# Start-up phase: splitting the constants load, per-block token-load semaphores, and a new order of modulation pieces, transposes and early projection on PE and DVE

A Trainium2 kernel in raw Bass, reviewed for correctness before it was run.

## The reference

~~~python
import jax, jax.numpy as jnp
from jax import lax
import numpy as np
D_MODEL = 2048
BATCH = 1
SEQ = 256
DEPTH = 1
GRID_W = 64
CTX_LEN = 256
F_WIDTH = D_MODEL // 2
F_GROUPS = 4
F_GW = F_WIDTH // F_GROUPS
M_HEADS = 8
M_WIDTH = D_MODEL // 2
M_DV = M_WIDTH // M_HEADS
M_DK = M_DV // 2
QK_WIDTH = 2 * M_HEADS * M_DK
N_GATES = 4 * M_HEADS
PROJ_WIDTH = F_WIDTH + QK_WIDTH + M_WIDTH + M_WIDTH + N_GATES
MIX_WIDTH = F_WIDTH + M_WIDTH
CHUNK = 64
CONV_K = 3
N_KEYS = 128
N_EXPERTS = N_KEYS * N_KEYS
PEER_HEADS = 8
PEER_TOPK = 16
PEER_QDIM = 256
PEER_BLOCK = 128
N_MOD = 6
EPS = 1e-6
kernel_name = 'hybrid_fnet_mlstm_peer_dit'
def rmsnorm(x, g):
    xf = x.astype(jnp.float32)
    y = xf * lax.rsqrt(jnp.mean(xf * xf, axis=-1, keepdims=True) + EPS)
    return (y * g.astype(jnp.float32)).astype(x.dtype)
def modulate(h, shift, scale):
    return h * (1 + scale) + shift
def split_proj(p, b_gate):
    o1 = F_WIDTH
    o2 = o1 + QK_WIDTH
    o3 = o2 + M_WIDTH
    o4 = o3 + M_WIDTH
    return p[..., :o1], p[..., o1:o2], p[..., o2:o3], p[..., o3:o4], p[..., o4:] + b_gate
def fourier_mix(u, g):
    B_, T, _ = u.shape
    uf = u.astype(jnp.float32).reshape(B_, T, F_GROUPS, F_GW)
    y = jnp.fft.fft2(uf, axes=(1, 3), norm='ortho').real
    return rmsnorm(y, g.reshape(F_GROUPS, F_GW)).reshape(B_, T, F_WIDTH).astype(u.dtype)
def conv_latent(u, w, rows):
    B_ = u.shape[0]
    img = u.reshape(B_, rows, GRID_W, QK_WIDTH)
    y = lax.conv_general_dilated(img, w[:, :, None, :].astype(u.dtype), (1, 1), 'SAME',
                                 dimension_numbers=('NHWC', 'HWIO', 'NHWC'),
                                 feature_group_count=QK_WIDTH)
    return y.reshape(u.shape)
def conv_context(u, w):
    y = lax.conv_general_dilated(u, w[CONV_K // 2][:, None, :].astype(u.dtype), (1,), 'SAME',
                                 dimension_numbers=('NWC', 'WIO', 'NWC'),
                                 feature_group_count=QK_WIDTH)
    return y
def mlstm_chunkwise(q, k, v, ig, lf, state):
    B_, H_, T, dk = q.shape
    dv = v.shape[-1]
    nc = T // CHUNK
    q = q.reshape(B_, H_, nc, CHUNK, dk)
    k = k.reshape(B_, H_, nc, CHUNK, dk)
    v = v.reshape(B_, H_, nc, CHUNK, dv)
    ig = ig.reshape(B_, H_, nc, CHUNK)
    lf = lf.reshape(B_, H_, nc, CHUNK)
    b = jnp.cumsum(lf, axis=-1)
    b_end = b[..., -1]
    a = b_end[..., None] - b + ig
    m_loc = jnp.max(a, axis=-1)
    kw = k * jnp.exp(a - m_loc[..., None])[..., None]
    C_chunk = jnp.einsum('bhcsk,bhcsv->bhckv', kw, v)
    n_chunk = jnp.sum(kw, axis=3)
    def step(carry, inp):
        C, n, m = carry
        Cc, ncnk, mc, be = inp
        m_new = jnp.maximum(be + m, mc)
        f_old = jnp.exp(be + m - m_new)
        f_new = jnp.exp(mc - m_new)
        C_new = f_old[..., None, None] * C + f_new[..., None, None] * Cc
        n_new = f_old[..., None] * n + f_new[..., None] * ncnk
        return (C_new, n_new, m_new), (C, n, m)
    xs = (jnp.moveaxis(C_chunk, 2, 0), jnp.moveaxis(n_chunk, 2, 0),
          jnp.moveaxis(m_loc, 2, 0), jnp.moveaxis(b_end, 2, 0))
    final, (C_prev, n_prev, m_prev) = lax.scan(step, state, xs)
    C_prev = jnp.moveaxis(C_prev, 0, 2)
    n_prev = jnp.moveaxis(n_prev, 0, 2)
    m_prev = jnp.moveaxis(m_prev, 0, 2)
    tri = jnp.tril(jnp.ones((CHUNK, CHUNK), dtype=bool))
    D = jnp.where(tri, b[..., :, None] - b[..., None, :] + ig[..., None, :], -jnp.inf)
    g = b + m_prev[..., None]
    m_j = jnp.maximum(g, jnp.max(D, axis=-1))
    S = jnp.einsum('bhcjk,bhcsk->bhcjs', q, k) * jnp.exp(D - m_j[..., None])
    inter = jnp.exp(g - m_j)
    num = inter[..., None] * jnp.einsum('bhcjk,bhckv->bhcjv', q, C_prev) + jnp.einsum('bhcjs,bhcsv->bhcjv', S, v)
    den = inter * jnp.einsum('bhcjk,bhck->bhcj', q, n_prev) + jnp.sum(S, axis=-1)
    h = num / jnp.maximum(jnp.abs(den), jnp.exp(-m_j))[..., None]
    return h.reshape(B_, H_, T, dv), final
def mlstm_mix(qk, v, o, gates, g, states):
    B_, T, _ = qk.shape
    heads = lambda t, d: t.astype(jnp.float32).reshape(B_, T, M_HEADS, d).transpose(0, 2, 1, 3)
    q = heads(qk[..., :QK_WIDTH // 2], M_DK)
    k = heads(qk[..., QK_WIDTH // 2:], M_DK) * (M_DK ** -0.5)
    vh = heads(v, M_DV)
    gt = gates.astype(jnp.float32).reshape(B_, T, 4, M_HEADS).transpose(2, 0, 3, 1)
    h_f, st_f = mlstm_chunkwise(q, k, vh, gt[0], jax.nn.log_sigmoid(gt[1]), states[0])
    rev = lambda t: jnp.flip(t, axis=2)
    h_b, st_b = mlstm_chunkwise(rev(q), rev(k), rev(vh), rev(gt[2]),
                                rev(jax.nn.log_sigmoid(gt[3])), states[1])
    h = (h_f + rev(h_b)).transpose(0, 2, 1, 3)
    h = rmsnorm(h, g.reshape(M_HEADS, M_DV)).reshape(B_, T, M_WIDTH)
    y = h * jax.nn.sigmoid(o.astype(jnp.float32))
    return y.astype(v.dtype), (st_f, st_b)
def peer(h, w_query, sub_keys, expert_u, expert_v):
    shape = h.shape
    blocks = h.reshape(-1, PEER_BLOCK, D_MODEL)
    def block(xb):
        q = (xb @ w_query).reshape(PEER_BLOCK, PEER_HEADS, 2, PEER_QDIM // 2)
        s = jnp.einsum('thpd,hpnd->thpn', q, sub_keys)
        sv, si = lax.top_k(s, PEER_TOPK)
        cand = (sv[:, :, 0, :, None] + sv[:, :, 1, None, :]).reshape(PEER_BLOCK, PEER_HEADS, PEER_TOPK * PEER_TOPK)
        cidx = (si[:, :, 0, :, None] * N_KEYS + si[:, :, 1, None, :]).reshape(PEER_BLOCK, PEER_HEADS, PEER_TOPK * PEER_TOPK)
        top_s, pos = lax.top_k(cand, PEER_TOPK)
        idx = jnp.take_along_axis(cidx, pos, axis=-1)
        gate = jax.nn.softmax(top_s.astype(jnp.float32), axis=-1)
        act = jax.nn.gelu(jnp.einsum('thkd,td->thk', expert_u[idx], xb).astype(jnp.float32))
        return jnp.einsum('thk,thkd->td', (gate * act).astype(xb.dtype), expert_v[idx])
    return lax.map(block, blocks).reshape(shape)
def setup_inputs(seed: int = 0) -> dict:
    key = jax.random.key(seed)
    ks = jax.random.split(key, 20)
    nrm = lambda k, shape, s: jax.random.normal(k, shape, jnp.float32) * s
    L, D = DEPTH, D_MODEL
    f_bias = jnp.linspace(3.0, 6.0, M_HEADS, dtype=jnp.float32)
    i_bias = jnp.zeros((M_HEADS,), jnp.float32)
    gate_base = jnp.concatenate([i_bias, f_bias, i_bias, f_bias])
    return {
        'x': nrm(ks[0], (BATCH, SEQ, D), 1.0),
        'c': nrm(ks[1], (BATCH, D), 1.0),
        'ctx': nrm(ks[2], (BATCH, CTX_LEN, D), 1.0),
        'c_ctx': nrm(ks[3], (D,), 1.0),
        'w_mod': nrm(ks[4], (L, D, N_MOD * D), 0.5 * D ** -0.5),
        'b_mod': nrm(ks[5], (L, N_MOD * D), 0.02),
        'g_norm_mix': 1.0 + nrm(ks[6], (L, D), 0.02),
        'g_norm_ffn': 1.0 + nrm(ks[7], (L, D), 0.02),
        'w_in': nrm(ks[8], (L, D, PROJ_WIDTH), D ** -0.5),
        'b_gate': gate_base + nrm(ks[9], (L, N_GATES), 0.1),
        'conv_qk': nrm(ks[10], (L, CONV_K, CONV_K, QK_WIDTH), 1.0 / CONV_K),
        'g_fourier': 1.0 + nrm(ks[11], (L, F_WIDTH), 0.02),
        'g_mlstm': 1.0 + nrm(ks[12], (L, M_WIDTH), 0.02),
        'w_out': nrm(ks[13], (L, MIX_WIDTH, D), MIX_WIDTH ** -0.5),
        'w_query': nrm(ks[14], (L, D, PEER_HEADS * PEER_QDIM), D ** -0.5),
        'sub_keys': nrm(ks[15], (L, PEER_HEADS, 2, N_KEYS, PEER_QDIM // 2), (PEER_QDIM // 2) ** -0.5),
        'expert_u': nrm(ks[16], (L, N_EXPERTS, D), D ** -0.5),
        'expert_v': nrm(ks[17], (L, N_EXPERTS, D), 1.0),
        'g_final': 1.0 + nrm(ks[18], (D,), 0.02),
    }
def reference(x, c, ctx, c_ctx, w_mod, b_mod, g_norm_mix, g_norm_ffn, w_in, b_gate, conv_qk,
              g_fourier, g_mlstm, w_out, w_query, sub_keys, expert_u, expert_v, g_final):
    B_, T, _ = x.shape
    rows = T // GRID_W
    zero = (jnp.zeros((B_, M_HEADS, M_DK, M_DV), jnp.float32),
            jnp.zeros((B_, M_HEADS, M_DK), jnp.float32),
            jnp.zeros((B_, M_HEADS), jnp.float32))
    for l in range(DEPTH):
        last = l == DEPTH - 1
        mod = jax.nn.silu(c) @ w_mod[l] + b_mod[l]
        mod_c = jax.nn.silu(c_ctx) @ w_mod[l] + b_mod[l]
        sh1, sc1, ga1, sh2, sc2, ga2 = jnp.split(mod[:, None, :], N_MOD, axis=-1)
        csh1, csc1, cga1, csh2, csc2, cga2 = jnp.split(mod_c, N_MOD)
        pc = modulate(rmsnorm(ctx, g_norm_mix[l]), csh1, csc1) @ w_in[l]
        four_c, qk_c, v_c, o_c, gates_c = split_proj(pc, b_gate[l])
        qk_c = jax.nn.silu(conv_context(qk_c, conv_qk[l]))
        y_mc, ctx_states = mlstm_mix(qk_c, v_c, o_c, gates_c, g_mlstm[l], (zero, zero))
        p = modulate(rmsnorm(x, g_norm_mix[l]), sh1, sc1) @ w_in[l]
        four, qk, v, o, gates = split_proj(p, b_gate[l])
        qk = jax.nn.silu(conv_latent(qk, conv_qk[l], rows))
        y_m, _ = mlstm_mix(qk, v, o, gates, g_mlstm[l], ctx_states)
        y = jnp.concatenate([fourier_mix(four, g_fourier[l]), y_m], axis=-1) @ w_out[l]
        x = x + ga1 * y
        h2 = modulate(rmsnorm(x, g_norm_ffn[l]), sh2, sc2)
        x = x + ga2 * peer(h2, w_query[l], sub_keys[l], expert_u[l], expert_v[l])
        if not last:
            yc = jnp.concatenate([fourier_mix(four_c, g_fourier[l]), y_mc], axis=-1) @ w_out[l]
            ctx = ctx + cga1 * yc
            hc2 = modulate(rmsnorm(ctx, g_norm_ffn[l]), csh2, csc2)
            ctx = ctx + cga2 * peer(hc2, w_query[l], sub_keys[l], expert_u[l], expert_v[l])
    return rmsnorm(x, g_final)
_drawn_inputs = setup_inputs
def setup_inputs(seed=0):
    import zlib
    import numpy as np
    out = dict(_drawn_inputs(seed))
    spreads = {}
    factors = {'g_norm_mix': 3.939,
     'g_fourier': 46.945,
     'g_mlstm': 74.277,
     'g_final': 23.292,
     'g_norm_ffn': 12.7}
    for name, (base, spread) in spreads.items():
        noise = np.random.default_rng([zlib.crc32(name.encode()), seed]).standard_normal(out[name].shape)
        drawn = base * np.exp(spread * noise) if base else spread * noise
        out[name] = __import__('jax').numpy.asarray(drawn.astype(out[name].dtype))
    for name, factor in factors.items():
        out[name] = (out[name] * factor).astype(out[name].dtype)
    return out
~~~

## The kernel before

This version passed the check below.

Parts that the change does not touch are left out, as marked.

~~~python
from contextlib import ExitStack
import numpy as np
import concourse.bass as bass
from concourse import mybir
from concourse.alu_op_type import AluOpType as ALU
F32 = mybir.dt.float32
U32 = mybir.dt.uint32
ACT = mybir.ActivationFunctionType
AX_X = mybir.AxisListType.X
P = 128
D = 2048
KB = D // P
T = 256
TB = T // P
GRID_W = 64
ROWS = T // GRID_W
CH = 512
KH = KB // 2
FW = D // 2
FG = 4
GW = FW // FG
MH = 8
DV = 128
DK = 64
EPS = 1e-6
PH = 8
NK = 128
TOPK = 16
FAR = -1e30
LOWEST = -3e38
HALF = T // 2 + 1
SINES = T // 2 - 1
SCORE_BANKS = ((0, 1), (2, 7))
FN_BANKS = ((5, 6), (0, 1))
ROW_SUM_BEHIND = [20, 31]
SPREAD_ORDER = (0, 1, 2, 3)
RANKS = TB * PH * TOPK
BLOCK_RANKS = PH * TOPK
EARLY_SLOTS = (4, 7, 8, 6) * 5
MIDDLE_SLOTS = (2, 3, 0, 1, 4, 7, 8, 6)
LATE_SLOTS = (2, 3, 0, 1, 4, 6, 5)
FIRST_SLOTS = EARLY_SLOTS + 2 * MIDDLE_SLOTS
LEAD = 40
FIRST_V = 9
LAG = 4
U_SLOTS, V_SLOTS = 9, 7
CLOSING = 24
SOFT_FIRST = 3
SOFT_AT = {16: 3, 36: 4, 60: 5} | {g * TOPK + 3: g + 1 for g in range(5, TB * PH - 1)}
NORM_AT = {52: 3, 64: 4, 77: 5} | {g * TOPK + TOPK // 2: g + 1 for g in range(5, TB * PH - 1)}
Y_BLOCKS = [*range(KB // 2, KB), *range(KB // 2)]
Y_BANKS = (3, 4, 5, 6, 3, 4, 5, 6, 4, 5, 6, 3, 4, 5, 6, 3)
Y_BEFORE = (None, None, None, None, 0, 1, 2, 3, 7, None, None, 6, 8, 9, 10, 11)
HALVES = (1, 0)
KEY_BANKS = (0, 1, 4, 5)
H2T_BANKS = ((4, 5, 6, 7), (4, 5, 4, 5))
PICK_STEPS = 14
ROWS_SPREAD_AT = (84, 92)
C_ID = 0
C_DFT = C_ID + P
C_MASK = C_DFT + 2 * CH
C_IOTA = C_MASK + 2 * P
C_ONE = C_IOTA + 16
C_EPS = C_ONE + 32
C_ZERO = C_EPS + 1
C_SEL = C_ZERO + P
C_GATE = C_SEL + 2
C_ALL = C_GATE + 104
V_C = 0
V_B = 32
V_G = 64
V_CONV = 80
V_ALL = V_CONV + 72
W_IN_CHUNKS = [3, 2, 4, 5, 6, 7, 0, 1]
GATE_ROWS = [0, 64, 32, 96]
NG = 104
MODB = 16
MODB_SCAN, MODB_LATE = 8, 12
QUARTERS, MODA_K = 4, KB // 4
MODA_BANKS = (0, 5)
X_BANK = 6
# ... lines 82 to 86 left out
U_BEFORE = [max((p for p in range(r) if u_slot(p) == u_slot(r)), default=None) for r in range(RANKS)]
U_LOADS = [sum(u_slot(p) == u_slot(r) for p in range(r + 1)) for r in range(RANKS)]
def constants():
    c = np.zeros((P, C_ALL), np.float32)
    c[:, C_ID:C_ID + P] = np.eye(P)
    for b in range(2):
# ... lines 93 to 97 left out
    c[:, C_MASK + P:C_MASK + 2 * P] = np.where(s >= j, 0.0, FAR)
    c[:, C_IOTA:C_IOTA + 16] = np.arange(16)
    c[:, C_ONE:C_ONE + 32] = 1.0
    c[:, C_EPS] = EPS
# ... lines 102 to 108 left out
def build(nc, x, c, ctx, c_ctx, w_mod, b_mod, g_norm_mix, g_norm_ffn, w_in, b_gate, conv_qk,
          g_fourier, g_mlstm, w_out, w_query, sub_keys, expert_u, expert_v, g_final, consts, out):
    with ExitStack() as stack:
        def sb(name, shape, dt=F32):
            return stack.enter_context(nc.sbuf_tensor(name, shape, dt))
        def sem(name):
            return stack.enter_context(nc.semaphore(name))
        ps = stack.enter_context(nc.psum_tensor("ps", [P, 8, CH], F32))
        ring = sb("ring", [P, 8, D])
        A = sb("A", [P, TB, D])
        B = sb("B", [P, TB, D])
        H = sb("H", [P, KB, CH])
        KT = sb("KT", [P, 4, 2 * T])
        QT = sb("QT", [P, 4, T])
        VX = sb("VX", [P, 4, MH, DV + 1])
        modrow = sb("modrow", [P, D])
        gy = sb("gy", [P, D])
        K = sb("K", [P, C_ALL])
# ... lines 127 to 148 left out
        W = [ringf[:, i * KH * CH:(i + 1) * KH * CH].rearrange("p (k n) -> p k n", k=KH)
             for i in range(4)]
        WA = [ringf[:, i * KH * CH:(i + 1) * KH * CH].rearrange("p (k n) -> p k n", k=MODA_K)
# ... lines 152 to 155 left out
        WO = [halves_of(W[1]), halves_of(W[0]),
# ... lines 157 to 163 left out
        WE = [KT[:], *(t.rearrange("p (k n) -> p k n", k=4) for t in (
# ... lines 165 to 181 left out
        h2T = yT
        keys_raw = gy[:].rearrange("p (h n) -> p h n", h=2 * PH)
        keysT = modrow[:].rearrange("p (h n) -> p h n", h=2 * PH)
        sc = Hf[:, 4096:8192]
        xtmp = QTf[:, 0:2 * CH]
        cand, work, grids = QTf[:, 256:512], QTf[:, 512:768], QTf[:, 256:768]
        siu, pos, half = (QTf[:, a:z].bitcast(U32) for a, z in ((768, 800), (800, 816), (816, 848)))
        halff, sv, si = QTf[:, 0:32], QTf[:, 848:880], QTf[:, 880:912]
        top, sel, eflt = QTf[:, 912:928], QTf[:, 928:960], QTf[:, 960:976]
        topd, dots, wgt, act_t, soft = (VXf[:, D + 256 * i:D + 256 * (i + 1)] for i in range(5))
        sums = VXf[:, D + 1280:D + 1296]
        qtok = flat(acc)[:, 2 * CH:3 * CH].rearrange("p (h t) -> p h t", h=2)
        eidx = flat(acc)[:, 0:256].bitcast(U32)
        u_rows = [*(ring[:, 4 + i, :] for i in range(4)), VXf[:, 0:D],
                  qh[:].rearrange("p a b t -> p (a b t)"), gwork[:], gy[:], KTf[:, 0:D]]
        v_rows = [*(ring[:, i, :] for i in range(4)), Hf[:, 0:D], Hf[:, D:2 * D], modrow[:]]
        diag = wgf[:, 0:4 * P].rearrange("p (s n) -> p s n", s=4)
        mb = qh[:].rearrange("p a b t -> p (a b t)").rearrange("p (s d t) -> p s d t", s=4, d=2)
        neg_dram = nc.dram_tensor("neg_rows", (2, MH, T), F32, kind="Internal").ap()
        mod_dram = nc.dram_tensor("mod_rows", (4, D), F32, kind="Internal").ap()
        names = """ym_ready picked pick_step ld_id ld_const ld_we ld_c ld_rows ld_x ld_ctx ld_wg ld_bg ld_gy ld_bm
        ld_x2 ld_gffn st_mod ld_ga1 ld_sc2 ld_sh2 rows_psum rows_spread ld_keys ld_gfin bg_zero silu_c vec_psum vec_ready vecz_zero vecz_ready moda_free
        modcol_psum mod_ready ssq std rstd xn_ready xT_psum ht_act ht_dve w_free m_free row_sum
        row_free proj_free gate_parts_psum gate_parts_ready gates_psum abs_ready ln_ready thr_in st_neg thr_ready u_ready uT_psum
        uT_ready kconv qconv k_ready q_ready ones_v fn1_done fn1_free fn2_done fn2_free s_done
        diag_in exp_done p_done num_done num_free y_ready yT_psum yT_ready
        g2_ready hsq fn_sines fn_squares out_free x1_ready ssq2 std2 h2_ready h2T_psum h2T_ready keys_psum
        keys_ready q_free out_tb0 qtok_psum qtok_ready qT_psum qT_ready score_psum score_ready u_free pair_free
        diag_ready exp_ready soft_ready bank_done ssq3 std3 final_ready stored dve act""".split()
        S = {n: sem(n) for n in names}
        w_ld = [sem(f"w_ld{i}") for i in range(2)]
        o_ld = [sem(f"o_ld{i}") for i in range(3)]
        m_ld = [sem(f"m_ld{i}") for i in range(2)]
        q_ld = [sem(f"q_ld{i}") for i in range(2)]
        mb_ld = [sem(f"mb_ld{i}") for i in range(4)]
        a_ld = [sem(f"a_ld{i}") for i in range(4)]
        u_ld = [sem(f"u_ld{i}") for i in range(U_SLOTS)]
        v_ld = [sem(f"v_ld{i}") for i in range(V_SLOTS)]
        def chain(engine, name):
            count = [0]
            def link(ins):
# ... lines 223 to 226 left out
        def dve_chain(engine):
            def steps(n):
                count = [0]
                def step(ins):
                    count[0] += 1
                    assert count[0] <= PICK_STEPS
                    ins.then_inc(S["pick_step"], 1)
                    engine.wait_ge(S["pick_step"], n * PICK_STEPS + count[0])
                return step
            return steps
        block = stack.enter_context(nc.Block())
        @block.sync
        def _(sp):
            sp.dma_start(ident, consts[:, C_ID:C_ID + P]).then_inc(S["ld_id"], 16)
            def load(piece, src, kh, n0):
                sp.dma_start(W[piece % 2], src[kh * KH * P:(kh + 1) * KH * P, n0].rearrange(
                    "(k p) n -> p k n", p=P)).then_inc(w_ld[piece % 2], 16)
            wm, wi = w_mod[0], w_in[0]
            def load_moda(piece):
                q, part = piece // 4, piece % 4
                if piece >= 4:
                    sp.wait_ge(S["w_free"], piece - 3)
                k0 = part * MODA_K * P
                for a in range(2):
                    n0 = a * D + q * CH
                    sp.dma_start(WA[part][:, :, a * CH:(a + 1) * CH], wm[k0:k0 + MODA_K * P, n0:n0 + CH
                                                                         ].rearrange(
                        "(k p) n -> p k n", p=P)).then_inc(a_ld[part], 16)
            def load_early(q):
                c0 = W_IN_CHUNKS[0] * CH
                sp.dma_start(WE[q], wi[4 * q * P:4 * (q + 1) * P, c0:c0 + CH].rearrange(
                    "(k p) n -> p k n", p=P)).then_inc(S["ld_we"], 16)
            load_moda(0)
            load_moda(1)
            sp.dma_start(K[:, P:C_ALL], consts[:, P:C_ALL]).then_inc(S["ld_const"], 16)
            blocks = [(B, ctx, "ld_ctx", 0), (B, ctx, "ld_ctx", 1), (A, x, "ld_x", 0), (A, x, "ld_x", 1)]
            for n, (tile, src, loaded, b) in enumerate(blocks, 2):
                sp.dma_start(tile[:, b, :], src[0, b * P:(b + 1) * P, :]).then_inc(S[loaded], 16)
                if n < 4:
                    load_moda(n)
            load_early(0)
            for q in range(1, QUARTERS):
                for part in range(4):
                    load_moda(4 * q + part)
                load_early(q)
            for i, n in enumerate(W_IN_CHUNKS[1:], 1):
                for kh in range(2):
                    sp.wait_ge(S["w_free"], 16 + 2 * i + kh - 1 if i > 1 else 13 + kh)
                    load(kh, wi, kh, bass.ds(n * CH, CH))
            sp.wait_ge(S["w_free"], 32)
            for piece in range(8):
                n, kh = piece // 2, HALVES[piece % 2]
                if piece == 2:
                    sp.wait_ge(S["num_done"], 4 * MH)
                if piece >= 3:
                    sp.wait_ge(S["w_free"], 32 + piece - 2)
                for i in range(2):
                    k0 = (kh * KH + 4 * i) * P
                    sp.dma_start(WO[piece % 3][i], w_out[0][k0:k0 + 4 * P, n * CH:(n + 1) * CH].rearrange(
                        "(k p) n -> p k n", p=P)).then_inc(o_ld[piece % 3], 16)
            def load_query(n, kh):
                base, loaded = (2, q_ld) if n % 2 == 0 else (0, w_ld)
                sp.dma_start(W[base + kh], w_query[0][kh * KH * P:(kh + 1) * KH * P,
                                                      n * CH:(n + 1) * CH].rearrange(
                    "(k p) n -> p k n", p=P)).then_inc(loaded[kh], 16)
            for kh in range(2):
                sp.wait_ge(S["m_free"], 2 * (MODB - 1) + kh + 1)
                load_query(0, kh)
            for n in range(1, 4):
                for i, kh in enumerate(HALVES):
                    sp.wait_ge(S["w_free"], 36 + 2 * n + i + 1)
                    load_query(n, kh)
            for b in range(TB):
                if b == 0:
                    sp.wait_ge(S["pair_free"], RANKS - 2)
                for n in range(4):
                    sp.wait_ge(S["final_ready"], 4 * b + n + 1)
                    part = slice(n * CH, (n + 1) * CH)
                    sp.dma_start(out[0, b * P:(b + 1) * P, part], B[:, b, part]
                                 ).then_inc(S["stored"], 16)
            sp.wait_ge(S["stored"], 16 * 4 * TB)
        @block.gpsimd
        def _(pool):
            nc.gpsimd.memset(bg[:], 0.0).then_inc(S["bg_zero"], 1)
            nc.gpsimd.memset(modrow[:], 0.0).then_inc(S["bg_zero"], 1)
            pool.wait_ge(S["bg_zero"], 2)
            pool.wait_ge(S["w_free"], 2)
            gates0 = 8 * CH
            pool.dma_start(wg[:], w_in[0][:, gates0:gates0 + 4 * MH].rearrange(
                "(k p) n -> p k n", p=P)).then_inc(S["ld_wg"], 16)
            for g, r in enumerate(GATE_ROWS):
                pool.dma_start(bg[r:r + MH, :], b_gate[0:1, g * MH:(g + 1) * MH].rearrange(
                    "a n -> n a")).then_inc(S["ld_bg"], 16)
            for j in range(4):
                pool.dma_start(modrow[32 * j:32 * j + 1, :].rearrange("a (r c) -> a r c", r=4),
                               b_mod[0:1, 2 * D:6 * D].rearrange("a (r j c) -> a j r c", r=4, j=4)[:, j]
                               ).then_inc(S["ld_bm"], 16)
            pool.wait_ge(S["w_free"], 16)
            wm = w_mod[0]
            def load(m, kh):
                pool.dma_start(W[2 + kh], wm[kh * KH * P:(kh + 1) * KH * P,
                                             bass.ds(m * CH + 2 * D, CH)].rearrange(
                    "(k p) n -> p k n", p=P)).then_inc(m_ld[kh], 16)
            for kh in range(2):
                load(0, kh)
            def load_from(m0, m1):
                with pool.Fori(m0, m1) as m:
# ... lines 334 to 336 left out
            load_from(1, MODB_SCAN + 1)
            pool.wait_ge(S["w_free"], 18)
            pool.dma_start(gy[:, 0:FW], g_fourier.to_broadcast([P, FW])).then_inc(S["ld_gy"], 16)
            pool.dma_start(gy[:, FW:D], g_mlstm.to_broadcast([P, FW])).then_inc(S["ld_gy"], 16)
            load_from(MODB_SCAN + 1, MODB_LATE)
            def store_row(r):
                pool.dma_start(mod_dram[r:r + 1, :].rearrange("a (j c) -> (a j) c", j=4),
                               modrow[0:P:32, r * CH:(r + 1) * CH]).then_inc(S["st_mod"], 16)
            def spread(r, dst, loaded):
                store_row(r)
                pool.wait_ge(S["st_mod"], 16 * (SPREAD_ORDER.index(r) + 1))
                pool.dma_start(dst, mod_dram[r:r + 1, :].to_broadcast([P, D])
                               ).then_inc(S[loaded], 16)
            pool.wait_ge(S["row_free"], 2)
            pool.wait_ge(S["w_free"], 32)
            spread(0, ga1, "ld_ga1")
            pool.wait_ge(S["num_done"], 4 * MH)
# ... lines 354 to 356 left out
            load_from(MODB_LATE, MODB_LATE + 1)
            pool.wait_ge(S["ym_ready"], 1)
            pool.dma_start(B[:, 1, :], x[0, P:2 * P, :]).then_inc(S["ld_x2"], 16)
            pool.dma_start(g2, g_norm_ffn.to_broadcast([P, D])).then_inc(S["ld_gffn"], 16)
# ... lines 361 to 370 left out
            pool.wait_ge(S["keys_psum"], 16)
            def gather(table, rows_, rank, loaded):
                nc.gpsimd.indirect_dma_start(
                    rows_, None, table,
                    bass.IndirectOffsetOnAxis(ap=eidx[:, rank:rank + 1], axis=0)
                ).then_inc(loaded, 16)
            def gather_u(r):
                if r % TOPK == 0:
                    pool.wait_ge(S["picked"], r // TOPK + 1)
                if U_BEFORE[r] is not None:
                    pool.wait_ge(S["u_free"], U_BEFORE[r] + 1)
# ... lines 382 to 387 left out
            for r in range(LEAD):
                if r == len(EARLY_SLOTS):
                    pool.wait_ge(S["w_free"], 45)
                if r == len(EARLY_SLOTS) + 2:
                    pool.wait_ge(S["w_free"], 46)
                gather_u(r)
            pool.wait_ge(S["w_free"], 48)
            pool.wait_ge(S["score_psum"], 10)
            for r in range(FIRST_V):
# ... lines 397 to 410 left out
        def _(act):
# ... lines 412 to 423 left out
            def squares(g):
                act.wait_ge(S["fn2_free"], g + 1)
                for b in range(TB):
                    ins = nc_a.activation(fn_junk[:, ((g % 2) * 2 + b) * GW:((g % 2) * 2 + b + 1) * GW],
                                          A[:, b, g * GW:(g + 1) * GW], ACT.Square,
                                          accum_out=st[:, 8 + b * FG + g:9 + b * FG + g])
                ins.then_inc(S["fn_squares"], 1)
            act.dma_start(rows[0:KB, 0:P], c[0].rearrange("(k p) -> k p", p=P)).then_inc(S["ld_c"], 16)
            act.dma_start(rows[KB:2 * KB, 0:P], c_ctx.rearrange("(k p) -> k p", p=P)
                          ).then_inc(S["ld_c"], 16)
            act.dma_start(rows[0:32, P:2 * P], b_mod[0, 0:2 * D].rearrange("(k p) -> k p", p=P)
                          ).then_inc(S["ld_rows"], 16)
            act.dma_start(rows[0:KB, 2 * P:3 * P], g_norm_mix[0].rearrange("(k p) -> k p", p=P)
                          ).then_inc(S["ld_rows"], 16)
            act.dma_start(conv_rows, conv_qk[0].rearrange("a b n -> (a b) n")
                          ).then_inc(S["ld_rows"], 16)
            act.wait_ge(S["ld_c"], 32)
            nc_a.activation(rows[:, 0:P], rows[:, 0:P], ACT.Silu).then_inc(S["silu_c"], 1)
            act.wait_ge(S["ld_const"], 16)
            for i, (tile, loaded) in enumerate(((B, "ld_ctx"), (A, "ld_x"))):
                act.wait_ge(S[loaded], 32)
                for b in range(TB):
                    o = (2 * i + b) * D
                    nc_a.activation(Hf[:, o:o + D], tile[:, b, :], ACT.Square,
                                    accum_out=st[:, 2 * i + b:2 * i + b + 1]).then_inc(S["ssq"], 1)
                act.wait_ge(S["ssq"], 2 * (i + 1))
                nc_a.activation(st[:, 4 + 2 * i:6 + 2 * i], st[:, 2 * i:2 * i + 2], ACT.Sqrt, bias=eps,
                                scale=1.0 / D).then_inc(S["std"], 1)
            for k in range(0, KB, 2):
                act.wait_ge(S["mod_ready"], k // MODA_K + 1)
                act.wait_ge(S["xT_psum"], k + 1)
                for side, c_ in ((0, 1), (1, 0)):
                    cols = slice(side * T, (side + 1) * T)
                    ins = nc_a.activation(H[:, k, cols], ps[:, X_BANK, cols], ACT.Identity,
                                          bias=shT[:, c_, k:k + 1], scale=gT[:, c_, k:k + 1])
                ins.then_inc(S["ht_act"], 1)
            act.wait_ge(S["gate_parts_psum"], 1)
            nc_a.copy(gate_parts, ps[:, 0, :]).then_inc(S["gate_parts_ready"], 1)
            act.wait_ge(S["ld_bg"], 64)
            act.wait_ge(S["gates_psum"], 1)
            nc_a.activation(gsb[:], ps[0:NG, 0, :], ACT.Identity, bias=bg[:]
                            ).then_inc(S["proj_free"], 1)
            group = 1
            for i, n in enumerate(W_IN_CHUNKS[:4]):
                act.wait_ge(S["w_free"], 16 + 2 * (i + 1))
                for j in range(4):
                    bank = ps[:, group % 7, :]
# ... lines 471 to 507 left out
            for h in range(MH):
# ... lines 509 to 511 left out
                if h % 2 == 1:
                    i = 4 + h // 2
                    n = W_IN_CHUNKS[i]
                    act.wait_ge(S["w_free"], 16 + 2 * (i + 1))
                    col = n * CH if n < 2 else FW + (n - 6) * CH
                    for b in range(TB):
# ... lines 518 to 630 left out
            def soft_of(g):
                act.wait_ge(S["picked"], g + 1)
                nc_a.activation(soft[:, g * TOPK:(g + 1) * TOPK], topd[:, g * TOPK:(g + 1) * TOPK],
                                ACT.Exp, accum_out=sums[:, g:g + 1]).then_inc(S["exp_ready"], 1)
            for n in range(1, 4):
                act.wait_ge(S["w_free"], 40 + 2 * (n + 1))
                for i in range(2):
                    nc_a.copy(qh[:, n % 2, 2 * i:2 * i + 2, :],
# ... lines 639 to 687 left out
        def _(pe):
            mm, tr = nc.tensor.matmul, nc.tensor.transpose
            pe.wait_ge(S["ld_id"], 16)
            pe.wait_ge(S["silu_c"], 1)
            pe.wait_ge(S["ld_rows"], 48)
            tr(ps[:, 7, V_C:V_C + 32], rows[:, 0:P], ident[0:32, 0:32])
            tr(ps[:, 7, V_B:V_B + 32], rows[:, P:2 * P], ident[0:32, 0:32])
# ... lines 695 to 698 left out
            ins.then_inc(S["vec_psum"], 1)
            def partial_mod(q, part):
                if part == 0 and q >= 1:
                    pe.wait_ge(S["moda_free"], q)
                pe.wait_ge(a_ld[part], 32 * (q + 1))
                for k in range(MODA_K):
                    kk, g = part * MODA_K + k, 32 * k
                    for a, bank in enumerate(MODA_BANKS):
                        ins = mm(ps[g:g + 32, bank, :], vecz[:, kk, :],
                                 WA[part][:, k, a * CH:(a + 1) * CH],
                                 start=part == 0, stop=part == 3)
                ins.then_inc(S["w_free"], 1)
            def columns_of_mod(q):
                pe.wait_ge(S["moda_free"], q + 1)
                if q >= 1:
# ... lines 714 to 722 left out
            def transpose_x(k):
# ... lines 724 to 727 left out
                for b in range(4):
                    src = (B, A)[b // 2][:, b % 2, k * P:(k + 1) * P]
                    ins = tr(ps[:, X_BANK, b * P:(b + 1) * P], src, ident)
                ins.then_inc(S["xT_psum"], 1)
            def project_early(k):
                if k % 4 == 0:
                    pe.wait_ge(S["ld_we"], 16 * (k // 4 + 1))
                wait_ht(k)
                for j in range(4):
                    ins = mm(ps[:, 1 + j, :], WE[k // 4][:, k % 4, j * P:(j + 1) * P], H[:, k, :],
                             start=k == 0, stop=k == KB - 1)
                if k >= KB - 2:
                    ins.then_inc(S["w_free"], 1)
            pe.wait_ge(S["vecz_ready"], 1)
            for part in range(4):
                partial_mod(0, part)
            pe.wait_ge(S["ld_const"], 16)
            columns_of_mod(0)
            pe.wait_ge(S["xn_ready"], 4)
            transpose_x(0)
            for q in range(QUARTERS):
                k, more = MODA_K * q, q + 1 < QUARTERS
                if more:
                    partial_mod(q + 1, 0)
                transpose_x(k + 1)
                project_early(k)
                if more:
                    partial_mod(q + 1, 1)
                    partial_mod(q + 1, 2)
                transpose_x(k + 2)
                project_early(k + 1)
                if more:
                    partial_mod(q + 1, 3)
                transpose_x(k + 3)
                project_early(k + 2)
                if more:
                    columns_of_mod(q + 1)
                    transpose_x(k + 4)
                project_early(k + 3)
            def gate_parts_of_projection():
                pe.wait_ge(S["ld_wg"], 16)
                for k in range(KB):
                    g = 32 * (k % 4)
                    ins = mm(ps[g:g + 32, 0, :], wg[:, k, :], H[:, k, :], start=k < 4,
                             stop=k >= KB - 4)
                ins.then_inc(S["gate_parts_psum"], 1)
            def sum_gates():
                pe.wait_ge(S["gate_parts_ready"], 1)
                mm(ps[0:NG, 0, :], gate_sel, gate_parts, start=True, stop=True
                   ).then_inc(S["gates_psum"], 1)
            def sum_row(r):
                pe.wait_ge(S["m_free"], 8 * (r + 1))
                if r >= 1:
# ... lines 781 to 784 left out
            def project(i, kh, banks):
                n = W_IN_CHUNKS[i]
                pe.wait_ge(w_ld[kh], 16 * i)
                for j, number in enumerate(banks):
# ... lines 789 to 800 left out
                    if j == len(banks) - 1:
                        ins.then_inc(S["w_free"], 1)
                    if (i, kh, j) == (1, 0, 0):
                        sum_gates()
# ... lines 805 to 834 left out
            def values(h):
                for d in range(2):
# ... lines 837 to 839 left out
                    for j in range(2):
                        blocks = [0, 1] + ([2] if j == 0 else [2, 3]) if d == 0 else \
                            [0, 1] + ([2, 3] if j == 0 else [3])
                        for i, b in enumerate(blocks):
                            ins = mm(ps[:, 3 + d, j * 256:j * 256 + DV + 1],
                                     wexp[:, d, b, j * P:(j + 1) * P], VX[:, b, h, :],
                                     start=i == 0, stop=i == len(blocks) - 1)
                        ins.then_inc(S["num_done"], 1)
            pe.wait_ge(S["proj_free"], 17)
# ... lines 849 to 863 left out
                for b in range(2):
                    for t in range(TB):
                        ins = mm(ps[:, FN_BANKS[g % 2][b], 0:2 * HALF],
                                 A[:, t, g * GW + b * P:g * GW + (b + 1) * P], dft_half[:, t],
                                 start=t == 0, stop=t == TB - 1)
                ins.then_inc(S["fn1_done"], 1)
            def channels(g):
                pe.wait_ge(S["fn1_free"], 2 * (g + 1))
                if g >= 2:
                    pe.wait_ge(S["fn2_free"], g - 1)
                for t in range(TB):
                    for part, first, n in ((0, 0, HALF), (1, 1, SINES)):
                        o = t * T + part * HALF
                        for b in range(2):
                            ins = mm(ps[:, (2, 7)[g % 2], o:o + n],
                                     pts[:, g % 2, b, part * T + t * P:part * T + (t + 1) * P],
                                     dft[:, b, part * T + first:part * T + first + n],
                                     start=b == 0, stop=b == 1)
                ins.then_inc(S["fn2_done"], 1)
            pe.wait_ge(S["proj_free"], 25)
            def transpose_y(i):
                if Y_BEFORE[i] is not None:
                    pe.wait_ge(S["yT_ready"], Y_BEFORE[i] + 1)
                for b in range(TB):
                    k = Y_BLOCKS[i]
                    ins = tr(ps[:, Y_BANKS[i], b * P:(b + 1) * P], A[:, b, k * P:(k + 1) * P], ident)
                ins.then_inc(S["yT_psum"], 1)
            positions(0)
            pe.wait_ge(S["p_done"], 2 * (MH - 1))
            positions(1)
            values(MH - 1)
            pe.wait_ge(S["row_free"], 2)
            channels(0)
            positions(2)
            channels(1)
            positions(3)
            channels(2)
            pe.wait_ge(S["ym_ready"], 1)
            pe.wait_ge(S["num_free"], 2 * MH)
            pe.wait_ge(S["fn1_free"], 2 * FG)
            for i in range(KB // 2):
                transpose_y(i)
            channels(3)
            def project_out(n, part, blocks=range(TB)):
                kh = HALVES[part]
                if part == 0 and n >= 2:
# ... lines 910 to 912 left out
                pe.wait_ge(o_ld[piece % 3], 32 * (piece // 3 + 1))
                for b in blocks:
                    for k in range(KH):
                        kk = kh * KH + k
                        if n == 0 and part == 0 and b == 0:
                            pe.wait_ge(S["yT_ready"], k + 1)
                        ins = mm(ps[:, 2 * (n % 2) + b, :], yT[:, kk, b * P:(b + 1) * P],
                                 WO[piece % 3][k // 4][:, k % 4, :], start=part == 0 and k == 0,
                                 stop=part == 1 and k == KH - 1)
                if TB - 1 in blocks:
                    ins.then_inc(S["w_free"], 1)
                return ins
            project_out(0, 0)
# ... lines 926 to 1001 left out
            query_head(1, 0, 4, KH)
            query_head(1, 1, 0, KH).then_inc(S["w_free"], 1)
            query_head(1, 0, KH, KB)
            query_head(1, 1, KH, KB)
            query_columns(1, 0).then_inc(S["w_free"], 1)
            head_scores(1, 0)
            query_columns(1, 1)
            head_scores(1, 1)
            for n in range(1, 4):
                if n == 3:
                    pe.wait_ge(S["q_free"], 2)
                for part, kh in enumerate(HALVES):
# ... lines 1014 to 1018 left out
                    for j in range(4):
                        for k in range(KH):
                            kk = kh * KH + k
                            ins = mm(ps[:, 2 * (n % 2) + j // 2, (j % 2) * T:(j % 2 + 1) * T],
                                     wq[:, k, j * P:(j + 1) * P], h2T[:, kk, :],
                                     start=part == 0 and k == 0 and j % 2 == 0,
                                     stop=part == 1 and k == KH - 1, skip_group_check=True)
                    ins.then_inc(S["w_free"], 1)
                pe.wait_ge(S["q_free"], 2 * n)
                for b in range(TB):
# ... lines 1029 to 1065 left out
        def _(dve):
# ... lines 1067 to 1096 left out
            def norm_tokens(i, tile, parts):
# ... lines 1098 to 1100 left out
                for cols in parts:
                    for b in range(TB):
                        v.tensor_scalar(tile[:, b, cols], tile[:, b, cols],
                                        st[:, 8 + 2 * i + b:9 + 2 * i + b], None, ALU.mult
                                        ).then_inc(S["xn_ready"], 1)
            def collect_mod(q):
                dve.wait_ge(S["w_free"], 4 * q + 4)
                for a, bank in enumerate(MODA_BANKS):
                    o = a * D + q * CH
                    ins = v.tensor_copy(moda[:, o:o + CH], ps[:, bank, :])
                ins.then_inc(S["moda_free"], 1)
            bias = vec[:, V_B:V_B + 32].rearrange("p (a k) -> p a k", a=2)
            def modulation(q):
                ks = slice(q * MODA_K, (q + 1) * MODA_K)
                both = lambda t: t.unsqueeze(1).to_broadcast([P, 2, MODA_K])
                dve.wait_ge(S["modcol_psum"], q + 1)
                cols = ps[:, 7, 0:4 * KB].rearrange("p (a k c) -> p a c k", a=2, c=2)
                v.tensor_tensor(shT[:, :, ks], cols[:, 0, :, ks], both(bias[:, 0, ks]), ALU.add)
                link(v.tensor_tensor(gT[:, :, ks], cols[:, 1, :, ks], both(bias[:, 1, ks]), ALU.add))
                v.scalar_tensor_tensor(out=gT[:, :, ks], in0=gT[:, :, ks], scalar=1.0,
                                       in1=both(vec[:, V_G + q * MODA_K:V_G + (q + 1) * MODA_K]),
                                       op0=ALU.add, op1=ALU.mult).then_inc(S["mod_ready"], 1)
                dve.wait_ge(S["mod_ready"], q + 1)
            def modulate_x(k):
                dve.wait_ge(S["xT_psum"], k + 1)
                for side, c_ in ((0, 1), (1, 0)):
                    cs = slice(side * T, (side + 1) * T)
                    ins = v.tensor_scalar(H[:, k, cs], ps[:, X_BANK, cs], gT[:, c_, k:k + 1],
                                          shT[:, c_, k:k + 1], ALU.mult, ALU.add)
                ins.then_inc(S["ht_dve"], 1)
            norm_tokens(0, B, (slice(0, D),))
            collect_mod(0)
            modulation(0)
            norm_tokens(1, A, (slice(0, CH), slice(CH, D)))
            for q in range(QUARTERS):
                modulate_x(MODA_K * q + 1)
                if q + 1 < QUARTERS:
                    collect_mod(q + 1)
                modulate_x(MODA_K * q + 3)
                if q + 1 < QUARTERS:
                    modulation(q + 1)
            def row_out(r):
                dve.wait_ge(S["row_sum"], r + 1)
                bias = modrow[:, r * CH:(r + 1) * CH]
                to = bias if r < 3 else row_tiles[0]
                v.tensor_tensor(to, ps[:, 7, :], bias, ALU.add).then_inc(S["row_free"], 1)
            def conv_k(j):
                taps = vec[:, V_CONV + 9 * (4 + j):V_CONV + 9 * (5 + j)]
                link(v.tensor_scalar(KT[:, j, 0:T], kraw[:, j, 0:T], taps[:, 4:5], None, ALU.mult))
                link(v.scalar_tensor_tensor(out=KT[:, j, 1:T], in0=kraw[:, j, 0:T - 1],
                                            scalar=taps[:, 3:4], in1=KT[:, j, 1:T],
                                            op0=ALU.mult, op1=ALU.add))
                link(v.scalar_tensor_tensor(out=KT[:, j, 0:T - 1], in0=kraw[:, j, 1:T],
                                            scalar=taps[:, 5:6], in1=KT[:, j, 0:T - 1],
                                            op0=ALU.mult, op1=ALU.add))
# ... lines 1156 to 1180 left out
            def scans():
# ... lines 1182 to 1203 left out
                v.tensor_tensor(t2[:, T:2 * T], t2[:, T:2 * T], t1[:, T:2 * T], ALU.add
                                ).then_inc(S["thr_in"], 1)
            dve.wait_ge(S["ld_bm"], 64)
            def conv_q(j):
                dve.wait_ge(S["proj_free"], 9)
# ... lines 1209 to 1282 left out
                ins = v.reduce_sum(hsq_sums[:, :, h], hsq_work, AX_X)
                if h == MH - 1:
                    ins.then_inc(S["hsq"], 1)
                else:
                    link(ins)
            def channel_sums(g):
                dve.wait_ge(S["fn_sines"], g + 1)
                cosines = ps[:, (2, 7)[g % 2], :].rearrange("p (b n) -> p b n", b=TB)[:, :, 1:HALF - 1]
                c0 = g * GW
                v.tensor_tensor(A[:, :, c0 + 1:c0 + HALF - 1], cosines, sines[:, g % 2], ALU.add)
                v.tensor_tensor(A[:, :, c0 + GW - 1:c0 + HALF - 1:-1], cosines, sines[:, g % 2],
                                ALU.subtract).then_inc(S["fn2_free"], 1)
            def weigh_gate(part):
                n = 6 + part
                dve.wait_ge(S["proj_free"], 17 + 2 * (W_IN_CHUNKS.index(n) - 3))
                dve.wait_ge(S["ld_gy"], 32)
                cols = slice(FW + part * CH, FW + (part + 1) * CH)
                for b in range(TB):
                    ins = v.tensor_tensor(A[:, b, cols], A[:, b, cols], gy[:, cols], ALU.mult)
                link(ins)
            diagonals(0)
            for h in range(MH):
                weigh(h)
                if h >= 1:
                    squares_of_head(h - 1)
                if h < MH - 1:
                    modb_half(MODB_SCAN + h // 2, h % 2)
                    diagonals(h + 1)
                divide(h)
                if h in (3, 5):
                    weigh_gate(h // 2 - 1)
            def weigh_outputs(b):
                for h in range(MH):
                    a = A[:, b, FW + h * DV:FW + (h + 1) * DV]
                    ins = v.scalar_tensor_tensor(out=a, in0=hm[:, b, h * DV:(h + 1) * DV],
                                                 scalar=st[:, 40 + b * MH + h:41 + b * MH + h], in1=a,
                                                 op0=ALU.mult, op1=ALU.mult)
                return ins
            squares_of_head(MH - 1)
            channel_sums(0)
            dve.wait_ge(S["std"], 3)
            link(v.reciprocal(st[:, 40:56], st[:, 40:56]))
            weigh_outputs(0)
            channel_sums(1)
            weigh_outputs(1).then_inc(S["ym_ready"], 1)
            channel_sums(2)
            channel_sums(3)
# ... lines 1330 to 1349 left out
            for n in range(4):
                modb(MODB_LATE + n)
                if n < 3:
                    dve.wait_ge(S["w_free"], 32 + 2 * n + 2)
                    for b in range(TB):
                        add_mixed(n, b)
# ... lines 1356 to 1374 left out
            modulate(0)
            dve.wait_ge(S["w_free"], 40)
            add_mixed(3, 1)
            modulate(1)
            iota = K[:, C_IOTA:C_IOTA + TOPK]
            steps = dve_chain(dve)
            def pick(g, n):
# ... lines 1382 to 1425 left out
                v.tensor_tensor(topd[:, g * TOPK:(g + 1) * TOPK], top,
                                top[:, 0:1].to_broadcast([P, TOPK]), ALU.subtract)
                v.tensor_copy(eidx[:, g * TOPK:(g + 1) * TOPK], eflt).then_inc(S["picked"], 1)
                dve.wait_ge(S["picked"], n + 1)
            def norm_soft(g):
                dve.wait_ge(S["exp_ready"], g + 1)
# ... lines 1432 to 1487 left out
INPUTS = ["x", "c", "ctx", "c_ctx", "w_mod", "b_mod", "g_norm_mix", "g_norm_ffn", "w_in", "b_gate",
          "conv_qk", "g_fourier", "g_mlstm", "w_out", "w_query", "sub_keys", "expert_u", "expert_v",
          "g_final"]
def kernel(**inputs):
# ... lines 1492 to 1496 left out
    args = [nc.dram_tensor(n, a.shape, mybir.dt.from_np(a.dtype), kind="ExternalInput").ap()
            for n, a in arrays.items()]
    out = nc.dram_tensor("out_x", (1, T, D), F32, kind="ExternalOutput").ap()
# ... lines 1500 to 1503 left out
~~~

## The change

The change shortens the start of the kernel by moving bytes that are not needed early out of the way of those that are. The Fourier and mask constants get their own later DMA with a semaphore `ld_dft`, the gate weights and bias rows wait until most modulation weights have been consumed, and each 128-token block of `ctx` and `x` has its own semaphore so that ScalarE can begin squaring as soon as one block lands. PE interleaves the second quarter's modulation pieces behind the transposes and early projections of the first four blocks, and DVE runs `modulate_x(1)` and `modulate_x(3)` before it collects that quarter.

~~~diff
--- before.py
+++ after.py
@@ -198,9 +198,9 @@
         diag = wgf[:, 0:4 * P].rearrange("p (s n) -> p s n", s=4)
         mb = qh[:].rearrange("p a b t -> p (a b t)").rearrange("p (s d t) -> p s d t", s=4, d=2)
         neg_dram = nc.dram_tensor("neg_rows", (2, MH, T), F32, kind="Internal").ap()
         mod_dram = nc.dram_tensor("mod_rows", (4, D), F32, kind="Internal").ap()
-        names = """ym_ready picked pick_step ld_id ld_const ld_we ld_c ld_rows ld_x ld_ctx ld_wg ld_bg ld_gy ld_bm
+        names = """ym_ready picked pick_step ld_id ld_const ld_dft ld_we ld_c ld_rows ld_x0 ld_x1 ld_ctx0 ld_ctx1 ld_wg ld_bg ld_gy ld_bm
         ld_x2 ld_gffn st_mod ld_ga1 ld_sc2 ld_sh2 rows_psum rows_spread ld_keys ld_gfin bg_zero silu_c vec_psum vec_ready vecz_zero vecz_ready moda_free
         modcol_psum mod_ready ssq std rstd xn_ready xT_psum ht_act ht_dve w_free m_free row_sum
         row_free proj_free gate_parts_psum gate_parts_ready gates_psum abs_ready ln_ready thr_in st_neg thr_ready u_ready uT_psum
         uT_ready kconv qconv k_ready q_ready ones_v fn1_done fn1_free fn2_done fn2_free s_done
@@ -257,10 +257,10 @@
                 sp.dma_start(WE[q], wi[4 * q * P:4 * (q + 1) * P, c0:c0 + CH].rearrange(
                     "(k p) n -> p k n", p=P)).then_inc(S["ld_we"], 16)
             load_moda(0)
             load_moda(1)
-            sp.dma_start(K[:, P:C_ALL], consts[:, P:C_ALL]).then_inc(S["ld_const"], 16)
-            blocks = [(B, ctx, "ld_ctx", 0), (B, ctx, "ld_ctx", 1), (A, x, "ld_x", 0), (A, x, "ld_x", 1)]
+            sp.dma_start(K[:, C_IOTA:C_ALL], consts[:, C_IOTA:C_ALL]).then_inc(S["ld_const"], 16)
+            blocks = [(B, ctx, "ld_ctx0", 0), (B, ctx, "ld_ctx1", 1), (A, x, "ld_x0", 0), (A, x, "ld_x1", 1)]
             for n, (tile, src, loaded, b) in enumerate(blocks, 2):
                 sp.dma_start(tile[:, b, :], src[0, b * P:(b + 1) * P, :]).then_inc(S[loaded], 16)
                 if n < 4:
                     load_moda(n)
@@ -268,8 +268,9 @@
             for q in range(1, QUARTERS):
                 for part in range(4):
                     load_moda(4 * q + part)
                 load_early(q)
+            sp.dma_start(K[:, P:C_IOTA], consts[:, P:C_IOTA]).then_inc(S["ld_dft"], 16)
             for i, n in enumerate(W_IN_CHUNKS[1:], 1):
                 for kh in range(2):
                     sp.wait_ge(S["w_free"], 16 + 2 * i + kh - 1 if i > 1 else 13 + kh)
                     load(kh, wi, kh, bass.ds(n * CH, CH))
@@ -309,9 +310,9 @@
         def _(pool):
             nc.gpsimd.memset(bg[:], 0.0).then_inc(S["bg_zero"], 1)
             nc.gpsimd.memset(modrow[:], 0.0).then_inc(S["bg_zero"], 1)
             pool.wait_ge(S["bg_zero"], 2)
-            pool.wait_ge(S["w_free"], 2)
+            pool.wait_ge(S["w_free"], 14)
             gates0 = 8 * CH
             pool.dma_start(wg[:], w_in[0][:, gates0:gates0 + 4 * MH].rearrange(
                 "(k p) n -> p k n", p=P)).then_inc(S["ld_wg"], 16)
             for g, r in enumerate(GATE_ROWS):
@@ -440,10 +441,10 @@
             act.wait_ge(S["ld_c"], 32)
             nc_a.activation(rows[:, 0:P], rows[:, 0:P], ACT.Silu).then_inc(S["silu_c"], 1)
             act.wait_ge(S["ld_const"], 16)
             for i, (tile, loaded) in enumerate(((B, "ld_ctx"), (A, "ld_x"))):
-                act.wait_ge(S[loaded], 32)
                 for b in range(TB):
+                    act.wait_ge(S[f"{loaded}{b}"], 16)
                     o = (2 * i + b) * D
                     nc_a.activation(Hf[:, o:o + D], tile[:, b, :], ACT.Square,
                                     accum_out=st[:, 2 * i + b:2 * i + b + 1]).then_inc(S["ssq"], 1)
                 act.wait_ge(S["ssq"], 2 * (i + 1))
@@ -744,20 +745,27 @@
             pe.wait_ge(S["ld_const"], 16)
             columns_of_mod(0)
             pe.wait_ge(S["xn_ready"], 4)
             transpose_x(0)
-            for q in range(QUARTERS):
+            for k in range(3):
+                transpose_x(k + 1)
+                project_early(k)
+                partial_mod(1, k)
+            partial_mod(1, 3)
+            project_early(3)
+            transpose_x(4)
+            columns_of_mod(1)
+            for q in range(1, QUARTERS):
                 k, more = MODA_K * q, q + 1 < QUARTERS
-                if more:
-                    partial_mod(q + 1, 0)
                 transpose_x(k + 1)
                 project_early(k)
                 if more:
+                    partial_mod(q + 1, 0)
                     partial_mod(q + 1, 1)
-                    partial_mod(q + 1, 2)
                 transpose_x(k + 2)
                 project_early(k + 1)
                 if more:
+                    partial_mod(q + 1, 2)
                     partial_mod(q + 1, 3)
                 transpose_x(k + 3)
                 project_early(k + 2)
                 if more:
@@ -880,8 +888,9 @@
                                      dft[:, b, part * T + first:part * T + first + n],
                                      start=b == 0, stop=b == 1)
                 ins.then_inc(S["fn2_done"], 1)
             pe.wait_ge(S["proj_free"], 25)
+            pe.wait_ge(S["ld_dft"], 16)
             def transpose_y(i):
                 if Y_BEFORE[i] is not None:
                     pe.wait_ge(S["yT_ready"], Y_BEFORE[i] + 1)
                 for b in range(TB):
@@ -1131,9 +1140,13 @@
             norm_tokens(0, B, (slice(0, D),))
             collect_mod(0)
             modulation(0)
             norm_tokens(1, A, (slice(0, CH), slice(CH, D)))
-            for q in range(QUARTERS):
+            modulate_x(1)
+            modulate_x(3)
+            collect_mod(1)
+            modulation(1)
+            for q in range(1, QUARTERS):
                 modulate_x(MODA_K * q + 1)
                 if q + 1 < QUARTERS:
                     collect_mod(q + 1)
                 modulate_x(MODA_K * q + 3)
@@ -1299,8 +1312,9 @@
                 cols = slice(FW + part * CH, FW + (part + 1) * CH)
                 for b in range(TB):
                     ins = v.tensor_tensor(A[:, b, cols], A[:, b, cols], gy[:, cols], ALU.mult)
                 link(ins)
+            dve.wait_ge(S["ld_dft"], 16)
             diagonals(0)
             for h in range(MH):
                 weigh(h)
                 if h >= 1:
~~~

## The check

The check is the build for the chip, then a run in the instruction-level simulator with its race detector on. The run must end, and the outputs must be finite and agree with the reference within bounds. The ways it can end:

A. it passes
B. a data race: two accesses to the same memory (SBUF, PSUM or DRAM) that nothing orders, a PSUM bank conflict among them
C. a semaphore race: a wait that different increments can meet, or an increment or clear that is not ordered with a wait and can change what the wait sees
D. deadlock or hang: instructions wait on each other for ever, whether the build finds the cycle, the simulator stops, or the run times out
E. NaN or inf turns up in an output or on the way
F. wrong values: finite, but they differ from the reference by more than the check allows
G. a read of memory that was never written or still holds another tile's data, or an access out of bounds
H. the build refuses the kernel: no space, an operand or instruction that the hardware rules do not allow, or a check of the builder such as low-precision accumulation
I. the chip stops the program with an error

## The review, before the run

**Split of K (least trusted).** The offsets are `C_DFT`=128, `C_MASK`=1152, `C_IOTA`=1408 and `C_ALL`=1691. The early DMA therefore covers iota, ones, eps, zeros, sel and gate. The late one covers exactly DFT and mask. Together with `ident` they tile K without gap or overlap.

Early users need only the early part: ACT uses `eps`, `columns_of_mod` presumably uses the sel columns, and the gate sum uses `gate_sel`. DFT is read by `positions` and `channels`, and PE calls both after `pe.wait_ge(S["ld_dft"], 16)`.

The mask belongs to the head weights. `diagonals` is its natural reader, and DVE waits for `ld_dft` before `diagonals(0)`. ACT cannot add a full mask tensor through a per-partition bias. The remaining doubt is an unseen mask or DFT reader in the omitted lines. Such a reader would be a race or a read of unwritten memory.

**Token semaphores.** SP increments `ld_ctx0/1` and `ld_x0/1` by 16 once each. ACT builds the same names with `f"{loaded}{b}"` and waits for 16 before each Square. DVE normalises in place after `std`, which ACT produces after `act.wait_ge(S["ssq"], 2 * (i + 1))`, so the order still carries over to DVE and PE. An omitted use of the removed names `ld_x` or `ld_ctx` would be a build error. The three omitted lines of `norm_tokens` fit a `std` wait and a reciprocal instead.

**`w_free` counts.** PE still issues `partial_mod(q, part)` in order, for counts 1 to 16. `project_early(14)` and `project_early(15)` then give 17 and 18. Every SP wait (`piece - 3`, then `13 + kh`) keeps its meaning. Against PE's projections no count arrives earlier than before, so no buffer reload starts sooner.

**PE/DVE/ACT cycle, first quarter.**
- `transpose_x(1)` needs ACT's k=0, and `transpose_x(2)` needs `modulate_x(1)`.
- `transpose_x(3)` needs ACT's k=2, which needs `xT_psum` 3.
- `partial_mod(1,3)` brings `w_free` to 8. `project_early(3)` and `transpose_x(4)` need `modulate_x(3)`, whose `xT_psum` 4 is already posted.
- DVE then runs `collect_mod(1)` on `w_free` 8, giving `moda_free` 2. This releases `columns_of_mod(1)`, and that in turn releases `modulation(1)`.

**Later quarters.** With q=1, DVE does `modulate_x(5)`, `collect_mod(2)` on `w_free` 12, `modulate_x(7)`, `modulation(2)`. PE issues `partial_mod(2,2)` and `partial_mod(2,3)` after `project_early(5)` and before `transpose_x(7)`. `columns_of_mod(2)` needs `collect_mod(2)`, and `transpose_x(8)` needs `modulate_x(7)`. The cycle closes, and q=2 repeats it. The last quarter has no further modulation. Blocks 0 to 15 are each transposed, modulated and projected once.

**PSUM.** Modulation uses banks 0 and 5, projection 1 to 4, transposes 6, columns 7. `partial_mod(q,0)` waits `moda_free` q before overwriting banks 0 and 5. Bank 6 reuse is guarded inside `transpose_x`, which is unchanged. Accumulations left open in banks 1 to 4 are not touched by starts in other banks.

**`ld_we` shared by several loads.** `load_early(1)` may be in flight when PE waits for 16. The Trainium skill's page "DMA: Bandwidth & Descriptors" warns about this pattern. The passing version had the same overlap on the same queue: `load_early(1)` needed only `w_free` 4 there too. The change does not widen it.

**Pool wait raised to 14.** `partial_mod(3,1)` provides it without any Pool load. `wg`, `bg` and `modrow` are consumed later behind `ld_wg`, `ld_bg` and `ld_bm`. The `W[2]`/`W[3]` loads still wait for 16. No cycle.

**Semaphore total.** About 140 named before and three more now, under the 256 given in the Trainium skill's overview page.

**Numerics.** The operations and the accumulation order in each bank are unchanged.

Chances: A 0.84, B 0.05, C 0.02, D 0.04, E 0.01, F 0.01, G 0.01, H 0.02, I 0.00.

Forecast: A.

## The result

The version failed with a semaphore race.

~~~text
SemaphoreRace: PE (I-4746) waits for semaphore $106 ld_we >= 16, which can be met by SP (I-66) (incremented it to 16) and also by SP (I-79) (incremented it to 32): on hardware the wait may pass after either.
~~~

## The repair

A later version passed the same check. Against the failing version:

~~~diff
--- before.py
+++ after.py
@@ -193,19 +193,19 @@
         qtok = flat(acc)[:, 2 * CH:3 * CH].rearrange("p (h t) -> p h t", h=2)
         eidx = flat(acc)[:, 0:256].bitcast(U32)
         u_rows = [*(ring[:, 4 + i, :] for i in range(4)), VXf[:, 0:D],
                   qh[:].rearrange("p a b t -> p (a b t)"), gwork[:], gy[:], KTf[:, 0:D]]
         v_rows = [*(ring[:, i, :] for i in range(4)), Hf[:, 0:D], Hf[:, D:2 * D], modrow[:]]
         diag = wgf[:, 0:4 * P].rearrange("p (s n) -> p s n", s=4)
         mb = qh[:].rearrange("p a b t -> p (a b t)").rearrange("p (s d t) -> p s d t", s=4, d=2)
         neg_dram = nc.dram_tensor("neg_rows", (2, MH, T), F32, kind="Internal").ap()
         mod_dram = nc.dram_tensor("mod_rows", (4, D), F32, kind="Internal").ap()
-        names = """ym_ready picked pick_step ld_id ld_const ld_dft ld_we ld_c ld_rows ld_x0 ld_x1 ld_ctx0 ld_ctx1 ld_wg ld_bg ld_gy ld_bm
+        names = """ym_ready picked pick_step ld_id ld_const ld_dft ld_we0 ld_we1 ld_we2 ld_we3 ld_c ld_rows ld_x0 ld_x1 ld_ctx0 ld_ctx1 ld_wg ld_bg ld_gy ld_bm
         ld_x2 ld_gffn st_mod ld_ga1 ld_sc2 ld_sh2 rows_psum rows_spread ld_keys ld_gfin bg_zero silu_c vec_psum vec_ready vecz_zero vecz_ready moda_free
         modcol_psum mod_ready ssq std rstd xn_ready xT_psum ht_act ht_dve w_free m_free row_sum
         row_free proj_free gate_parts_psum gate_parts_ready gates_psum abs_ready ln_ready thr_in st_neg thr_ready u_ready uT_psum
         uT_ready kconv qconv k_ready q_ready ones_v fn1_done fn1_free fn2_done fn2_free s_done
         diag_in exp_done p_done num_done num_free y_ready yT_psum yT_ready
         g2_ready hsq fn_sines fn_squares out_free x1_ready ssq2 std2 h2_ready h2T_psum h2T_ready keys_psum
         keys_ready q_free out_tb0 qtok_psum qtok_ready qT_psum qT_ready score_psum score_ready u_free pair_free
         diag_ready exp_ready soft_ready bank_done ssq3 std3 final_ready stored dve act""".split()
         S = {n: sem(n) for n in names}
@@ -249,19 +249,19 @@
                 k0 = part * MODA_K * P
                 for a in range(2):
                     n0 = a * D + q * CH
                     sp.dma_start(WA[part][:, :, a * CH:(a + 1) * CH], wm[k0:k0 + MODA_K * P, n0:n0 + CH
                                                                          ].rearrange(
                         "(k p) n -> p k n", p=P)).then_inc(a_ld[part], 16)
             def load_early(q):
                 c0 = W_IN_CHUNKS[0] * CH
                 sp.dma_start(WE[q], wi[4 * q * P:4 * (q + 1) * P, c0:c0 + CH].rearrange(
-                    "(k p) n -> p k n", p=P)).then_inc(S["ld_we"], 16)
+                    "(k p) n -> p k n", p=P)).then_inc(S[f"ld_we{q}"], 16)
             load_moda(0)
             load_moda(1)
             sp.dma_start(K[:, C_IOTA:C_ALL], consts[:, C_IOTA:C_ALL]).then_inc(S["ld_const"], 16)
             blocks = [(B, ctx, "ld_ctx0", 0), (B, ctx, "ld_ctx1", 1), (A, x, "ld_x0", 0), (A, x, "ld_x1", 1)]
             for n, (tile, src, loaded, b) in enumerate(blocks, 2):
                 sp.dma_start(tile[:, b, :], src[0, b * P:(b + 1) * P, :]).then_inc(S[loaded], 16)
                 if n < 4:
                     load_moda(n)
             load_early(0)
@@ -726,19 +726,19 @@
                     wait_ht(k - 1)
                 if k == CH // P:
                     pe.wait_ge(S["xn_ready"], 6)
                 for b in range(4):
                     src = (B, A)[b // 2][:, b % 2, k * P:(k + 1) * P]
                     ins = tr(ps[:, X_BANK, b * P:(b + 1) * P], src, ident)
                 ins.then_inc(S["xT_psum"], 1)
             def project_early(k):
                 if k % 4 == 0:
-                    pe.wait_ge(S["ld_we"], 16 * (k // 4 + 1))
+                    pe.wait_ge(S[f"ld_we{k // 4}"], 16)
                 wait_ht(k)
                 for j in range(4):
                     ins = mm(ps[:, 1 + j, :], WE[k // 4][:, k % 4, j * P:(j + 1) * P], H[:, k, :],
                              start=k == 0, stop=k == KB - 1)
                 if k >= KB - 2:
                     ins.then_inc(S["w_free"], 1)
             pe.wait_ge(S["vecz_ready"], 1)
             for part in range(4):
                 partial_mod(0, part)
~~~

## Why

The fault is one semaphore, `ld_we`, counting four loads. `load_early(q)` adds 16 to it for each quarter. `project_early(k)` waits at k = 0, 4, 8 and 12 with `pe.wait_ge(S["ld_we"], 16 * (k // 4 + 1))`. Only k = 0 waits for 16, so the reported wait is the one in `project_early(0)`.

The two SP instructions can be counted out. After `load_early(0)`, SP issues `load_moda(4)` to `load_moda(7)`, each one wait and two DMAs, and then `load_early(1)`. That is 12 instructions between the two loads, which fits I-66 and I-79.

The last SP wait before `load_early(1)` is `w_free` 4 (`piece - 3` for piece 7). `partial_mod(0, 3)` posts that count, and PE runs it well before `project_early(0)`. SP may therefore have both loads in flight while PE waits for 16. Nothing makes `load_early(1)` wait for PE to pass that point.

All of this was already true in the version that passed. What differed was the PE order:

- **Before:** `transpose_x(0)`, `partial_mod(1, 0)`, `transpose_x(1)`, `project_early(0)`. `partial_mod(1, 0)` waits for `a_ld[0]` >= 64, which needs `load_moda(4)`. SP issues that load after `load_early(0)` on the same queue. PE had thus seen a later load of that queue complete before it tested `ld_we` for 16.
- **After:** `transpose_x(0)`, `transpose_x(1)`, `project_early(0)`, `partial_mod(1, 0)`. In the printed code, every SP load that PE's progress needs before the `ld_we` wait is issued before `load_early(0)`: the identity, the four modulation pieces, the early constants and the token blocks. The wait for 16 is then PE's only evidence that `WE[0]` has landed, and either increment can meet it.

The same cover was lost for q = 1 and q = 2, where `partial_mod(q + 1, 0)` also moved behind `project_early(4q)`. The run reports only the first wait. Whether the other two would be reported is not run.

The repair gives each quarter its own semaphore. The names `ld_we0` to `ld_we3` replace `ld_we`, the load increments `S[f"ld_we{q}"]`, and PE waits with `pe.wait_ge(S[f"ld_we{k // 4}"], 16)`. Each semaphore receives one completion of 16, so its wait can be met only by the load that it guards. This cures the fault rather than silencing the check, because the wait now proves that its own data has landed. Every line of the repair belongs to this.

The repaired version keeps the new PE and DVE orders, the split of K with `ld_dft`, the per-block token semaphores and the Pool wait of 14. It passes, so none of those needed repair. Putting `partial_mod(q + 1, 0)` back in front of `project_early(4q)` might also satisfy the check; that is not run.

The evidence does not show the checker's rule. It may credit the order of loads on one queue, or it may use only what had happened by the time of the wait in its run. Both readings fit the earlier pass and this failure. In the first, the moved `partial_mod` is what exposes the wait; in the second it is the likeliest cause, though the change also moved the times of other loads and waits.

## On a chip

It could do harm: by the Trainium skill's page "DMA: Bandwidth & Descriptors", engines finish independently, so early +1s from `load_early(1)` can fill the 16 while part of `WE[0]` has not landed, and the first projection would then use wrong weights. An engine would have to run ahead by its share of eight 1 MiB modulation loads and of `load_early(1)` itself (the sizes are from the code), so it may be rare; nothing shown measures it. In the earlier order the same page supports real safety, since both loads have 128 partitions outermost and use all 16 engines, and each engine's increment for `load_moda(4)` lands only after its earlier writes.

## The review in hindsight

The review reached the right semaphore, under "`ld_we` shared by several loads", and saw that `load_early(1)` may be in flight at PE's wait for 16. It then dismissed it: "The passing version had the same overlap on the same queue: `load_early(1)` needed only `w_free` 4 there too. The change does not widen it."

That step compared only the producer's side, when SP may issue the second load. It assumed without checking that PE knew the same things when it reached the wait. The diff shows otherwise: the old loop ran `partial_mod(q + 1, 0)` before `project_early(k)`, and the new code runs it after. `pe.wait_ge(a_ld[part], 32 * (q + 1))` inside it is a wait on a load that SP issues after `load_early(q)`. Listing PE's waits ahead of `ld_we` >= 16 in both versions would have shown the cover disappear.

The place named as least trusted, the split of K, stayed unchanged in the version that passed.

## What to carry to other kernels

When a change reorders a consumer, list the waits that stood before each semaphore wait in the old order and see which of them are now behind it; an unrelated-looking wait may have been what made a shared count safe. When several DMAs in flight add to one semaphore, a wait for the first one's total does not prove that the first one landed. Give each load in flight its own semaphore, as the repair did. That an overlap passed in the old version does not clear it once the order around it has changed.
